# A change to a kernel

A Trainium2 kernel in Tile for eight cores. Each change is traced through the code before it is run; then its result is given, and at the end why.

## The inputs

From the reference program:

~~~python
D_MODEL = 1024
BATCH = 1
SEQ = 512
DEPTH = 2
N_MEM = 256
EPS = 1e-6
MOBA_HEADS = 8
MOBA_HEAD_DIM = 64
MOBA_BLOCK = 256
MOBA_TOPK = 3
MOBA_Q_CHUNK = 64
A_WIDTH = MOBA_HEADS * MOBA_HEAD_DIM
POOL_WINDOWS = (2, 4, 8, 16)
POOL_GROUP = 128
POOL_WIDTH = POOL_GROUP * len(POOL_WINDOWS)
EV_IN = 3 * A_WIDTH + POOL_WIDTH
EV_MIX = A_WIDTH + POOL_WIDTH
SGU_GROUPS = 4
SGU_GROUP = 128
SGU_CHUNK = 128
SGU_WIDTH = SGU_GROUPS * SGU_GROUP
DN_HEADS = 4
DN_HEAD_DIM = 128
DN_WIDTH = DN_HEADS * DN_HEAD_DIM
DN_CONV = 4
DN_CHUNK = 64
OD_SPLITS = [2 * SGU_WIDTH, 2 * SGU_WIDTH + 3 * DN_WIDTH,
             2 * SGU_WIDTH + 4 * DN_WIDTH, 2 * SGU_WIDTH + 4 * DN_WIDTH + DN_HEADS]
OD_IN = 2 * SGU_WIDTH + 4 * DN_WIDTH + 2 * DN_HEADS
OD_MIX = SGU_WIDTH + DN_WIDTH
XATTN_HEADS = 4
XATTN_HEAD_DIM = D_MODEL // XATTN_HEADS
D_FF = 256 * ((8 * D_MODEL // 3 + 255) // 256)
FFN_CONV = 3
N_EVEN = (DEPTH + 1) // 2
N_ODD = DEPTH // 2
~~~

The reference program's inputs, by name, type and shape, before any split over the cores:

~~~text
x: bfloat16 [1, 512, 1024]
mem: bfloat16 [1, 256, 1024]
mem_norm: bfloat16 [1024]
norm_mix: bfloat16 [2, 1024]
norm_xattn: bfloat16 [2, 1024]
norm_ffn: bfloat16 [2, 1024]
ev_w_in: bfloat16 [1, 1024, 2048]
pool_w: bfloat16 [1, 4, 128, 128]
pool_scale: bfloat16 [1, 512]
ev_w_out: bfloat16 [1, 1024, 1024]
od_w_in: bfloat16 [1, 1024, 3080]
sgu_ln_g: bfloat16 [1, 512]
sgu_ln_b: bfloat16 [1, 512]
sgu_w: bfloat16 [1, 4, 128, 128]
sgu_b: bfloat16 [1, 4, 128]
dn_conv: bfloat16 [1, 4, 1536]
dn_a_log: bfloat16 [1, 4]
dn_dt_bias: bfloat16 [1, 4]
dn_norm_g: bfloat16 [1, 128]
od_w_out: bfloat16 [1, 1024, 1024]
xattn_wq: bfloat16 [2, 1024, 1024]
xattn_wkv: bfloat16 [2, 1024, 2048]
xattn_wo: bfloat16 [2, 1024, 1024]
ffn_w_up: bfloat16 [2, 1024, 5632]
ffn_conv: bfloat16 [2, 3, 5632]
ffn_w_down: bfloat16 [2, 2816, 1024]
final_norm: bfloat16 [1024]
~~~

## The kernel

This version passes the check below. Parts that the changes do not touch are left out, as marked.

~~~python
import numpy as np
import ml_dtypes
from concourse import mybir
import concourse.bass as bass
BF = mybir.dt.bfloat16
F32 = mybir.dt.float32
F16 = mybir.dt.float16
AF = mybir.ActivationFunctionType
ALU = mybir.AluOpType
AX = mybir.AxisListType
EPS = 1e-6
ALL8 = ("core_a", "core_b", "hbm")
G8 = [list(range(8))]
DBG = None
def input_shard_spec():
    return {"ffn_w_down": (None, ALL8, None)}
def _consts():
    i = np.arange(128)
    ident = np.eye(128)
    ones = np.ones((128, 128))
    bias = np.where(i[None, :] <= i[:, None], 0.0, -1e30)
    sl = (i[:, None] > i[None, :]) * 1.0
    su = (i[:, None] < i[None, :]) * 1.0
    ui = (i[:, None] <= i[None, :]) * 1.0
# ... lines 25 to 36 left out
def kernel(tc, ins, outs):
# ... lines 38 to 43 left out
    V, S, P, T = nc.vector, nc.scalar, nc.gpsimd, nc.tensor
    with tc.sbuf_pool(name="cst", bufs=1) as cp, tc.sbuf_pool(name="wk", bufs=1) as wp, \
# ... lines 46 to 58 left out
        NS = mybir.DependencyInfo(mybir.DependencyClass.NoSync, mybir.DependencyReason.DATA)
        SY = mybir.DependencyInfo(mybir.DependencyClass.Sync, mybir.DependencyReason.DATA)
        LNEXP, SILU, GELU = "natural_log_exp_and_others", "silu_and_others", "gelu_apprx_tanh_and_others"
        def after(a, b, kind=NS):
            tc.add_manual_dep(a.ins, b.ins.name, kind, reason="order")
        def preload(name, prev=None):
            p = S.preload_act_table_set(name)
            if prev is not None:
                after(p, prev)
            return p
        wz = cp.tile([128, 512], BF, name="wz")
        V.memset(wz[:], 0.0)
        pwarm = pp.tile([128, 512], F32, name="pwarm", tag="warm", bufs=1)
        def warm(n):
            for _ in range(n):
                T.matmul(pwarm[:], lhsT=wz[:, 0:128], rhs=wz[:], start=True, stop=True)
        def psf(name):
            return pp.tile([128, 512], F32, name=name, tag="ps", bufs=7)
        def psb(name):
            return pp.tile([128, 1024], BF, name=name, tag="ps", bufs=7)
        def psh(name):
            return pp.tile([128, 1024], F16, name=name, tag="ps", bufs=7)
# ... lines 81 to 83 left out
        gall = cp.tile([16, 128], BF, name="gall")
        cb = cp.tile([128, 3, 128], BF, name="cb")
        sl_(out=cb[:], in_=cb_d[:].rearrange("p (a n) -> p a n", a=3))
        sl_(out=gall[:, :], in_=ins["norm_mix"][:, :].rearrange("l (k f) -> (l k) f", f=128))
        identb, onesb, mbias = [cb[:, k, :] for k in range(3)]
        xnat = [wp.tile([128, 2, 1024], BF, name=f"xnat{t}", tag=f"pay{t}", bufs=1) for t in range(2)]
# ... lines 90 to 93 left out
        wa = ep.tile([128, 8, 128], BF, name="wa")
        wb = ep.tile([128, 8, 128], BF, name="wb")
# ... lines 96 to 100 left out
        cf = cp.tile([128, 2, 128], F32, name="cf")
        ld(out=cf[:], in_=cf_d[:].rearrange("p (a n) -> p a n", a=2))
        uif, idf = cf[:, 0, :], cf[:, 1, :]
        memn = ep.tile([128, 2, 1024], BF, name="memn")
        ld(out=memn[:], in_=ins["mem"][0].rearrange("(t p) n -> p t n", p=128))
        NG = 74
        galb = cp.tile([NG, 128], BF, name="galb")
        gl(out=galb[0:8, :], in_=ins["mem_norm"][:].rearrange("(k f) -> k f", f=128))
        gl(out=galb[73:74, :], in_=ins["pool_scale"][:, bass.ds(gp_hd * 128, 128)])
        pw = ep.tile([64, 128], BF, name="pw")
        pwf = ins["pool_w"][0].rearrange("g c d -> (g c) d")
        gl(out=pw[:], in_=pwf[bass.ds(g64, 64), :])
        band = cp.tile([128, 3, 128], F16, name="band")
# ... lines 114 to 125 left out
        def load_wkv(l):
            w = ep.tile([128, 8, 256], BF, name=f"wkv{l}")
            src = ins["xattn_wkv"][l].rearrange("(k p) n -> p k n", p=128)
            ld(out=w[:, :, 0:128], in_=src[:, :, bass.ds(pid * 128, 128)])
            ld(out=w[:, :, 128:256], in_=src[:, :, bass.ds(pid * 128 + 1024, 128)])
            wkv.append(w)
        load_wkv(0)
        evo = wp.tile([128, 2, 1024], BF, name="evo", tag="ag0", bufs=1)
        evo_p, wo_a = evo[:, 0, :], evo[0:64, 1, :]
        ld(out=evo_p, in_=ins["ev_w_out"][0][bass.ds(hd * 128 + 512, 128), :])
        wo_m0 = cp.tile([128, 1024], F16, name="wo_m0")
        ld(out=wo_a, in_=ins["ev_w_out"][0][bass.ds(c64, 64), :])
        chh = cp.tile([128, 4, 128], F16, name="chh")
        ld(out=chh[:], in_=ch_d[:].rearrange("p (a n) -> p a n", a=4))
        ident, ones, nsl, ui = [chh[:, k, :] for k in range(4)]
        xown = wp.tile([64, 1024], BF, name="xown", tag="act", bufs=1)
# ... lines 142 to 144 left out
        def load_xattn(l):
            wq[l] = cp.tile([128, 8, 1024], BF, name=f"wq{l}", tag="wq", bufs=1)
            wox[l] = cp.tile([128, 8, 1024], BF, name=f"wox{l}", tag="wox", bufs=1)
            r = []
            for k in range(0, 8, 2):
                r.append(ld(out=wq[l][:, k:k + 2, :], in_=ins["xattn_wq"][l].rearrange("(k p) n -> p k n", p=128)[:, k:k + 2, :]))
            for k in range(0, 8, 2):
                r.append(ld(out=wox[l][:, k:k + 2, :], in_=ins["xattn_wo"][l].rearrange("(k p) n -> p k n", p=128)[:, k:k + 2, :]))
            return r
        wup, wdn = [None, None], [None, None]
        def load_ffn(l):
            wup[l] = cp.tile([128, 8, 2, 352], BF, name=f"wup{l}", tag="wup", bufs=1)
            wdn[l] = cp.tile([128, 3, 1024], BF, name=f"wdn{l}", tag="wdn", bufs=1)
            src = ins["ffn_w_up"][l].rearrange("(k p) n -> p k n", p=128)
            r = []
            for q in range(2):
                r.append(ld(out=wup[l][:, :, q, :], in_=src[:, :, bass.ds(pid * 352 + 2816 * q, 352)]))
            r.append(ld(out=wdn[l][:, 0:2, :], in_=ins["ffn_w_down"][l][0:256, :].rearrange("(k p) n -> p k n", p=128)))
            r.append(ld(out=wdn[l][0:96, 2, :], in_=ins["ffn_w_down"][l][256:352, :]))
            return r
        fcr = cp.tile([12, 352], BF, name="fcr")
        ld(out=fcr[:], in_=ins["ffn_conv"][:, :, :].rearrange("l j (q n) -> (l j q) n", q=2)[:, bass.ds(pid * 352, 352)])
        load_xattn(0)
        epst = cp.tile([128, 3], F32, name="epst")
        V.memset(epst[:, 0:1], EPS)
        V.memset(epst[:, 1:2], 4 * EPS)
        V.memset(epst[:, 2:3], -float(np.log(16.0)))
        gcol = cp.tile([128, 16 + NG], F32, name="gcol")
        warm(8)
        pg = psb("pg")
        T.transpose(pg[:, 0:16], gall[:, :], identb[0:16, 0:16])
        V.tensor_copy(gcol[:, 0:16], pg[:, 0:16])
        G_MIX = 0
        G_MEM, G_XA, G_FF, G_FIN, G_DNC, G_DNP, G_DNG, G_PS = [16 + z for z in (0, 8, 24, 40, 48, 60, 72, 73)]
        def rsqrt_act(out, in_, scale):
            S.activation(out, in_, AF.Ln, scale=scale, bias=epst[0:out.shape[0], 0:1])
            return S.activation(out, out, AF.Exp, scale=-0.5)
        ssx = ep.tile([128, 4], F32, name="ssx")
        def sqx(t):
            junk = wp.tile([128, 1024], BF, name="junkx", tag="y", bufs=4)
            return S.activation(junk[:], xnat[t // 2][:, t % 2, :], AF.Square, accum_out=ssx[:, t:t + 1])
# ... lines 186 to 192 left out
        xT = [wp.tile([128, 4, 512], BF, name=f"xT{a}", tag=f"rc{a}", bufs=1) for a in range(2)]
        for b in range(4):
            (S.copy if b == 2 else V.tensor_copy)(xT[b // 2][:, 2 * (b % 2):2 * (b % 2) + 2, :].rearrange("p a n -> p (a n)"), psx[b][:])
        wah, wal, wbh, wbl = [ep.tile([128, 8, 128], F16, name=n) for n in ("wah", "wal", "wbh", "wbl")]
# ... lines 197 to 205 left out
        rsb = wp.tile([128, 4, 128], F32, name="rsb", tag="y", bufs=4)
        V.tensor_copy(rsb[:], ssx[:].unsqueeze(2).to_broadcast([128, 4, 128]))
        qs8 = cp.tile([128, 1], F32, name="qs8")
        V.memset(qs8[0:64, :], 0.125)
        V.memset(qs8[64:128, :], 1.0)
        ssm = ep.tile([128, 2], F32, name="ssm")
        RB = wp.tile([128, 512], F32, name="RB", tag="y", bufs=4)
        pwT = ep.tile([128, 64], F16, name="pwT")
        P.tensor_copy(wo_m0[0:64, :], wo_a)
        memT = ep.tile([128, 8, 256], F16, name="memT")
        memL = ep.tile([128, 8, 256], F16, name="memL")
        qv = ep.tile([128, 512], F32, name="qv")
        kp = ep.tile([128, 512], F32, name="kp")
        pqv, pkp = psf("pqv"), psf("pkp")
        WS = (((wah, wal), pqv), ((wbh, wbl), pkp))
        def main_mm(k, ws, ps):
            for j in range(2):
                T.matmul(ps[:], lhsT=ws[j][:, k, :], rhs=xT[k // 4][:, k % 4, :], start=(k + j == 0), stop=(k + j == 8))
# ... lines 224 to 247 left out
        st = ep.tile([128, 4, 4], F32, name="st")
# ... lines 249 to 260 left out
        vp = ep.tile([128, 4, 2, 64], F16, name="vp")
        vpl = ep.tile([128, 4, 2, 64], F16, name="vpl")
        fl = lambda a: a.rearrange("p a b c -> p (a b c)")
        pes = []
        for z, (i, n, pS) in enumerate(pSs):
            V.reduce_max(st[:, i, 1:2], pS[:, 0:n], axis=AX.X, negate=True)
            pe = ep.tile([128, 512], F16, name="pe", bufs=4)
# ... lines 268 to 276 left out
        def mem_k(l, part):
            if part == 0:
                kvs[l] = psf("pk")
            pk = kvs[l]
            for k in range(8):
                T.matmul(pk[:, 0:256], lhsT=wkv[l][:, k, 0:128], rhs=(memT, memL)[part][:, k, :], start=(k + part == 0), stop=(k == 7 and part == 1 - l))
        def mem_v(l):
            pk, pv_ = kvs[l], psf("pv_")
            if l == 0:
                rsm = wp.tile([128, 2, 128], F32, name="rsm", tag="rsm", bufs=1)
# ... lines 287 to 293 left out
            KT = F32 if l == 0 else F16
            ks = ep.tile([128, 256], KT, name=f"ks{l}")
            vs_ = ep.tile([128, 256], F16, name=f"vs_{l}")
# ... lines 297 to 300 left out
        def mem_send(l):
            KT, ks, vs_ = kvs[l]
            kt = cp.tile([128, 8, 256], KT, name=f"kt{l}")
            vt = cp.tile([128, 8, 256], F16, name=f"vt{l}")
            with tc.collective(replica_groups=G8, shared_outs=[kt[:], vt[:]], sems=2, stream="kv") as cc:
                i1 = cc.remote_dma_broadcast_einops(kt[:], ks[:], remote_sem=cc.sems[0], repeat="R p f -> S p R f")
                i2 = cc.remote_dma_broadcast_einops(vt[:], vs_[:], remote_sem=cc.sems[1], repeat="R p f -> S p R f")
                cc.wait_inc(cc.sems[0], i1, acquire=[kt[:]])
                cc.wait_inc(cc.sems[1], i2, acquire=[vt[:]])
            kv.append((kt, vt))
        RBm = ep.tile([128, 256], F32, name="RBm")
        mix = ep.tile([128, 512], F16, name="mix")
        pmix = psf("pmix")
        pTss = []
        def att_T(z):
            (i, n, pS), pe = pSs[z], pes[z]
            pT = psh("pT")
            for j in range(i + 1):
                T.transpose(pT[:, 128 * j:128 * j + 128], pe[:, 128 * j:128 * j + 128], ident)
            pTs = ep.tile([128, 512], F16, name="pTs", bufs=2)
            V.tensor_copy(pTs[:, 0:n], pT[:, 0:n])
            pTss.append(pTs)
        def att_O(z):
            i, n, pS = pSs[z]
            for j in range(i + 1):
                for y, vv in enumerate((vp, vpl)):
                    T.matmul(pmix[0:64, 128 * i:128 * i + 128], lhsT=vv[:, j, 0, :], rhs=pTss[z][:, 128 * j:128 * j + 128], start=(j + y == 0), stop=(j == i and y == 1))
# ... lines 328 to 356 left out
        for t in range(2):
            junk = wp.tile([128, 1024], BF, name="junkm", tag="y", bufs=4)
            S.activation(junk[:], memn[:, t, :], AF.Square, accum_out=ssm[:, t:t + 1])
        rsqrt_act(ssm[:], ssm[:], 1.0 / 1024)
        h = wp.tile([128, 512], F32, name="h_in", tag="h", bufs=3)
        S.copy(h[:], px[:, 0:512])
        def lastpool():
            return next(i for i in reversed(nc.cur_bb.bb.instructions) if i.engine == mybir.EngineType.Pool)
        cnt = [0]
        lastev = [None]
        def evac(out, in_):
            cnt[0] += 1
            lastev[0] = S.copy(out, in_) if cnt[0] % 2 else V.tensor_copy(out, in_)
        def H(hf):
            return slice(256 * hf, 256 * hf + 256)
        def proj_exchange(parts, nm, pre=None):
            pay = [wp.tile([128, 8, 256], F16, name=f"pay{a}" + nm, tag=f"pay{a}", bufs=1) for a in range(2)]
            rc = [wp.tile([128, 8, 256], F16, name=f"rc{a}" + nm, tag=f"rc{a}", bufs=1) for a in range(2)]
# ... lines 375 to 390 left out
        def gather(srcs, nm, dt=F16, extra=None):
            ev = [wp.tile([128, 8, 256], dt, name=f"ag{a}" + nm, tag=f"ag{a}", bufs=1) for a in range(2)]
            if extra is not None:
                srcs, ev = srcs + [extra[0]], ev + [extra[1]]
            n = len(ev)
            with tc.collective(replica_groups=G8, shared_outs=[e[:] for e in ev], sems=n) as cc:
                inc = [cc.remote_dma_broadcast_einops(ev[a][:], srcs[a], remote_sem=cc.sems[a], repeat="R p f -> S p R f") for a in range(n)]
                for a in range(n):
                    cc.wait_inc(cc.sems[a], inc[a], acquire=[ev[a][:]])
            return ev
        def r3(ap):
            return ap.rearrange("p (k t) -> p k t", t=64)
        def bc(col, hf):
            return gcol[:, col + 4 * hf:col + 4 * hf + 4].unsqueeze(2).to_broadcast([128, 4, 64])
        def b4t(ap):
            return ap.unsqueeze(1).to_broadcast([128, 4, 64])
        last = [None]
        def add_partials(rc, hprev, nm):
            pss = []
            for a in range(2):
                ps = psf("psum" + nm)
                T.matmul(ps[:, 0:256], lhsT=idf, rhs=hprev[:, H(a)], start=True, stop=False)
                pss.append(ps)
            for a in range(2):
                for r in range(8):
                    T.matmul(pss[a][:, 0:256], lhsT=ident, rhs=rc[a][:, r, :], start=False, stop=(r == 7))
            return [ps[:, 0:256] for ps in pss]
        def save(hs, nm, prev):
            h = wp.tile([128, 512], F32, name="h" + nm, tag="h", bufs=3)
            for a in range(2):
                after(V.tensor_copy(h[:, H(a)], hs[a]), prev)
            if DBG: DBG({"m0": "h_mix0"}.get(nm, "h_" + nm), h[:])
            return h
        def squares(hs, nm):
            sq = [wp.tile([128, 256], BF, name=f"sq{a}" + nm, tag=f"sq{a}", bufs=2) for a in range(2)]
            for a in range(2):
                S.activation(sq[a][:], hs[a], AF.Square)
            return sq
        def stats(sq, nm, bias=None):
            pm = psf("pm" + nm)
            for k in range(8):
                T.matmul(pm[:, 0:64], lhsT=onesb, rhs=sq[k // 4][:, 64 * (k % 4):64 * (k % 4) + 64], start=(k == 0), stop=(k == 7))
            rs = wp.tile([128, 64], F32, name="rs" + nm, tag="rs", bufs=2)
            S.activation(rs[:], pm[:, 0:64], AF.Ln, scale=1.0 / 1024, bias=epst[:, 0:1])
            last[0] = S.activation(rs[:], rs[:], AF.Exp, scale=-0.5, bias=0.0 if bias is None else bias)
            return rs
        lastq = [None]
        def xattn(l, hs, hnm):
            nm = f"x{l}"
            xh = wp.tile([128, 512], F16, name="xh" + nm, tag="xh", bufs=1)
            sq = squares(hs, nm)
            if l == 0:
                xgf = wp.tile([128, 512], F32, name="xgf" + nm, tag="xgn", bufs=2)
                xl = wp.tile([128, 512], F16, name="xl" + nm, tag="xl", bufs=1)
# ... lines 445 to 456 left out
            qT = wp.tile([128, 512], F32 if l == 0 else F16, name="qT" + nm, tag="qT", bufs=1)
            pscs = [psf("psc0"), psf("psc1")]
            def qmm(a):
                for ft in range(4):
                    for k in range(8):
                        for j, xx in enumerate(xin):
                            T.matmul(pqs[a][:, 64 * ft:64 * ft + 64], lhsT=wq[l][:, k, 128 * (4 * a + ft):128 * (4 * a + ft) + 128], rhs=xx[:, 64 * k:64 * k + 64], start=(k + j == 0), stop=(k == 7 and j == len(xin) - 1))
            sx = wp.tile([128, 8], F32, name="sx" + nm, tag="sx", bufs=2)
            pe = wp.tile([128, 512], F16, name="pex" + nm, tag="pex", bufs=2)
            def smm(a):
                V.tensor_tensor(r3(qT[:, H(a)]), r3(pqs[a][:, 0:256]), b4t(rs[:]), op=ALU.mult)
                for b in range(2):
                    o = pscs[a][64 * b:64 * b + 64, 0:256]
                    for j in range(2):
                        f = 2 * (2 * a + b) + j
                        T.matmul(o, lhsT=qT[:, 64 * f:64 * f + 64], rhs=kt[:, f, :], start=(j == 0), stop=(j == 1))
                V.reduce_max(sx[:, 2 + a:3 + a], pscs[a][:, 0:256], axis=AX.X, negate=True)
                lastq[0] = S.activation(pe[:, H(a)], pscs[a][:, 0:256], AF.Exp, bias=sx[:, 2 + a:3 + a], accum_out=sx[:, 4 + a:5 + a])
                V.reciprocal(sx[:, 6 + a:7 + a], sx[:, 4 + a:5 + a])
                V.tensor_scalar(pe[:, H(a)], pe[:, H(a)], sx[:, 6 + a:7 + a], None, op0=ALU.mult)
            pTs = [wp.tile([128, 256], F16, name=f"pTs{a}" + nm, tag=f"pTsx{a}", bufs=1) for a in range(2)]
            oT = wp.tile([128, 512], F16, name="oT" + nm, tag="oT", bufs=2)
            def tmm(a):
                pT = psh("pTx")
                for m in range(2):
                    T.transpose(pT[:, 128 * m:128 * m + 128], pe[:, 256 * a + 128 * m:256 * a + 128 * m + 128], ident)
                V.tensor_copy(pTs[a][:], pT[:, 0:256])
            def vmm(a):
                po = psf("pox")
                for fl_ in range(4):
                    b, f = fl_ // 2, 4 * a + fl_
                    for m in range(2):
                        T.matmul(po[:, 64 * fl_:64 * fl_ + 64], lhsT=vt[:, f, 128 * m:128 * m + 128], rhs=pTs[a][:, 128 * m + 64 * b:128 * m + 64 * b + 64], start=(m == 0), stop=(m == 1))
                S.copy(oT[:, H(a)], po[:, 0:256])
# ... lines 491 to 508 left out
        def norm_T(hs, gofs, nm, hnm=None, final=False):
            sq = squares(hs, nm)
            xg = wp.tile([128, 512], F32, name="xgn" + nm, tag="xgn", bufs=2)
# ... lines 512 to 515 left out
            xn = wp.tile([128, 512], F16, name="xn" + nm, tag="xn", bufs=2)
# ... lines 517 to 523 left out
            for a in range(2):
                xn = wp.tile([128, 256], F16, name=f"xn{a}" + nm, tag=f"xnh{a}", bufs=1)
# ... lines 526 to 538 left out
        fcol = cp.tile([128, 3, 12], F32, name="fcol")
        TW = (128, 128, 96)
# ... lines 541 to 546 left out
        def lm(**kw):
            m2loads.append(ld(**kw))
        odw = ins["od_w_in"][0].rearrange("(k p) n -> p k n", p=128)
        wqkv = cp.tile([128, 8, 384], BF, name="wqkv")
        wgu = cp.tile([128, 8, 128], BF, name="wgu")
        wvs = cp.tile([128, 8, 64], BF, name="wvs")
        wba = cp.tile([128, 8, 8], BF, name="wba")
        oneh = cp.tile([128, 4], F32, name="oneh")
        oneh_d = nc.inline_tensor(np.eye(4, dtype=np.float32), name="oneh")
        wo_m1 = cp.tile([128, 1024], BF, name="wo_m1")
        sguw = cp.tile([128, 128], BF, name="sguw")
        sgub = cp.tile([1, 128], BF, name="sgub")
        lng = cp.tile([128, 2, 64], BF, name="lng")
        dsc = cp.tile([128, 2, 4], BF, name="dsc")
# ... lines 561 to 578 left out
        def ag_rhs(ev, k):
            return ev[k // 4][:, :, 64 * (k % 4):64 * (k % 4) + 64]
        def p8(ap):
            return ap.rearrange("p (r t) -> p r t", r=8)
        def ffn(l, ev, nm):
            act = wp.tile([128, 3, 512], F16, name="act" + nm, tag="act", bufs=1)
            ys = {}
            def up(i, q, pu, ks):
                m = TW[i]
                for k in ks:
                    mm = T.matmul(p8(pu[0:m, :]), lhsT=wup[l][:, k, q, 128 * i:128 * i + m], rhs=ag_rhs(ev, k), start=(k == 0), stop=(k == 7))
                return mm
            def conv(i, q, pu):
                m = TW[i]
                y = wp.tile([128, 512], F32, name="y" + nm, tag="y", bufs=4)
                y2 = wp.tile([128, 512], F16, name="y2" + nm, tag="y2", bufs=4)
                c = lambda j: fcol[0:m, i, l * 6 + j * 2 + q:l * 6 + j * 2 + q + 1]
                P.memset(y[0:m, 0:2], 0.0)
                S.activation(y[0:m, 2:512], pu[0:m, 0:510], AF.Copy, scale=c(0))
                V.scalar_tensor_tensor(y[0:m, 1:512], pu[0:m, 0:511], c(1), y[0:m, 1:512], op0=ALU.mult, op1=ALU.add)
                V.scalar_tensor_tensor(y2[0:m, :], pu[0:m, :], c(2), y[0:m, :], op0=ALU.mult, op1=ALU.add)
                ys[(i, q)] = y2
            def glu(i):
                m = TW[i]
                sg = wp.tile([128, 512], F16, name="sg" + nm, tag="sg", bufs=2)
                ls = S.activation(sg[0:m, :], ys[(i, 0)][0:m, :], AF.Silu)
                V.tensor_tensor(act[0:m, i, :], sg[0:m, :], ys[(i, 1)][0:m, :], op=ALU.mult)
                return ls
# ... lines 607 to 648 left out
        dp = dpc.__enter__()
        xn, h = norm_T(hs, G_MIX + 8, "m1", "f0")
        sb = dp.tile([128, 7, 4], F32, name="sb")
        bb, xa, t1, t2, xm, al, dt_ = [sb[:, k, :] for k in range(7)]
        bg = dp.tile([128, 8], F32, name="bg")
        ebg = dp.tile([128, 8, 8], F32, name="ebg")
# ... lines 655 to 664 left out
        S.activation(t1, t1, AF.Exp, scale=-1.0)
        e0 = S.activation(t2, t2, AF.Ln, bias=1.0)
        plG = preload(GELU, e0)
        V.tensor_scalar(xm, xa, 0.0, None, op0=ALU.max)
        V.tensor_scalar(t1, t1, 1.0, None, op0=ALU.add)
        V.reciprocal(bg[:, 0:4], t1)
        V.tensor_tensor(xm, xm, t2, op=ALU.add)
# ... lines 672 to 674 left out
        dg = dp.tile([128, 3, 4, 128], F16, name="dg")
# ... lines 676 to 679 left out
        raw = dp.tile([128, 3, 515], F16, name="raw")
        P.memset(raw[:, :, 0:3], 0.0)
        lnq = dp.tile([128, 2], F32, name="lnq")
        V.memset(lnq[:, 0:1], -0.5 * float(np.log(128.0)))
        V.memset(lnq[:, 1:2], 0.0)
        qkvT = dp.tile([128, 3, 512], F16, name="qkvT")
        pjs, sqk = {}, {}
        def proj(q, ks=range(8)):
            if 0 in ks:
                pjs[q] = psf("pj")
            pj = pjs[q]
            for k in ks:
                T.matmul(p8(pj[:]), lhsT=wqkv[:, k, 128 * q:128 * q + 128], rhs=ag_rhs(ev, k), start=(k == 0), stop=(k == 7))
            if 7 not in ks:
                return
            S.copy(raw[:, q, 3:515], pj[:])
        def conv4(q, pl_):
            pcv = psf("pcv")
            for j in range(4):
                T.matmul(pcv[:], lhsT=dg[:, q, j, :], rhs=raw[:, q, j:j + 512], start=(j == 0), stop=(j == 3))
            th = wp.tile([128, 512], F32, name="th", tag="y", bufs=4)
            t_ = S.activation(th[:], pcv[:], AF.Tanh, scale=0.5)
            after(t_, pl_)
            if q < 2:
                sqk[q] = wp.tile([128, 512], BF, name=f"sqk{q}", tag="y", bufs=4)
            V.scalar_tensor_tensor(qkvT[:, q, :], th[:], 1.0, pcv[:], op0=ALU.add, op1=ALU.mult)
            if q < 2:
                V.tensor_tensor(sqk[q][:], qkvT[:, q, :], qkvT[:, q, :], op=ALU.mult)
            return t_
        r4 = lambda a: a.rearrange("p (i n) -> p i n", i=4)
        r2 = lambda a: a.rearrange("p (i n) -> p i n", i=2)
        b4 = lambda m: m.unsqueeze(1).to_broadcast([128, 4, 128])
# ... lines 712 to 715 left out
        bsel = dp.tile([128, 4, 2, 4], F32, name="bsel")
        sel = dp.tile([128, 4, 2], F32, name="sel")
        for p in range(2):
            hp = slice(64 * p, 64 * p + 64)
            for z in range(2):
                V.tensor_tensor(bsel[hp, :, z, :], ebg[hp, :, 4 * z:4 * z + 4].rearrange("p (i two) e -> p two i e", two=2)[:, p], oneh[hp, :].unsqueeze(1).to_broadcast([64, 4, 4]), op=ALU.mult)
        rd = V.tensor_reduce(sel[:], bsel[:], axis=AX.X, op=ALU.add)
        ldf = load_ffn(1)
        for d in load_xattn(1) + ldf[0:2]:
            after(d, rd, SY)
        beta, gg = sel[:, :, 0], sel[:, :, 1]
        sm = dp.tile([128, 7, 4], F32, name="sm")
        gc, egc, bgc, dlast, lastg, elast, bh = [sm[:, k, :] for k in range(7)]
        V.tensor_scalar(bh, beta, 0.5, None, op0=ALU.mult)
        ghalf = dp.tile([64, 1], F32, name="ghalf")
        V.tensor_scalar(ghalf[:], gcol[0:64, G_DNG:G_DNG + 1], 0.5, None, op0=ALU.mult)
        gbc = wp.tile([128, 4, 128], F32, name="gbc", tag="y", bufs=4)
        V.tensor_copy(gbc[:], gg.unsqueeze(2).to_broadcast([128, 4, 128]))
        gu = dp.tile([128, 512], F32, name="gu")
        vs = dp.tile([128, 4, 64], F32, name="vs")
        proj(0, range(4, 8))
        conv4(1, plG)
        pgc, pR = psf("pgc"), psf("pR")
        T.matmul(pgc[:, 0:4], lhsT=uif, rhs=gg, start=True, stop=True)
# ... lines 740 to 743 left out
        V.tensor_tensor(dlast, lastg, gc, op=ALU.subtract)
        dec = dp.tile([128, 3, 512], F32, name="dec")
# ... lines 746 to 750 left out
        set1 = []
        def lx(ins_, pl_=None):
            after(ins_, set1[-1] if set1 else pl)
            set1.append(ins_)
        m0 = dp.tile([128, 512], F32, name="m0")
        m1 = dp.tile([128, 512], F32, name="m1")
        rqh = dp.tile([128, 2, 512], F16, name="rqh")
        qn = dp.tile([128, 512], F16, name="qn")
        kn = dp.tile([128, 512], F16, name="kn")
        qd = dp.tile([128, 512], F16, name="qd")
        pns, rqk = {}, {}
        def norm_mm(q):
            pns[q] = psf("pn")
            T.matmul(pns[q][:], lhsT=onesb, rhs=sqk[q][:], start=True, stop=True)
        pgu, pvs = psf("pgu"), psf("pvs")
        def gate_mm(ks):
            for k in ks:
                T.matmul(p8(pgu[:]), lhsT=wgu[:, k, :], rhs=ag_rhs(ev, k), start=(k == 0), stop=(k == 7))
        def vs_mm(rs_):
            for r in rs_:
                o = pvs[64 * (r % 2):64 * (r % 2) + 64, 128 * (r // 2):128 * (r // 2) + 64]
                for k in range(8):
                    mm = T.matmul(o, lhsT=ev[k // 4][:, r, 64 * (k % 4):64 * (k % 4) + 64], rhs=wvs[:, k, :], start=(k == 0), stop=(k == 7))
            return mm
# ... lines 775 to 779 left out
        for q in (1, 0):
            rqk[q] = wp.tile([128, 512], F32, name=f"rqk{q}", tag="y", bufs=4)
# ... lines 782 to 785 left out
            if q:
                for i in range(4):
                    sl = slice(128 * i, 128 * i + 128)
                    V.scalar_tensor_tensor(m0[:, sl], dec[:, 0, sl], beta[:, i:i + 1], nsl, op0=ALU.mult, op1=ALU.mult)
            V.tensor_tensor((kn if q else qn)[:], qkvT[:, q, :], rqh[:, q, :], op=ALU.mult)
        lx(S.activation(egc, gc, AF.Exp))
        V.tensor_tensor(bgc, beta, egc, op=ALU.mult)
        lx(S.activation(dlast, dlast, AF.Exp))
        lx(S.activation(elast, lastg, AF.Exp))
        lx(S.activation(dec[:, 1, :], dec[:, 1, :], AF.Exp))
        P.tensor_tensor(r4(m1[:]), r4(dec[:, 1, :]), b4(ui), op=ALU.mult)
        expR = dp.tile([128, 512], F16, name="expR")
        lx(S.activation(expR[:], pR[:], AF.Exp))
        def ht(nm, a):
            return dp.tile([128, 256], F16, name=f"{nm}_{a}", tag=f"{nm[0:2]}{a}", bufs=2)
# ... lines 801 to 809 left out
        for a in range(2):
# ... lines 811 to 815 left out
            X[a] = ht("Xx0", a)
            V.tensor_tensor(r2(X[a][:]), r2(Pm[a][:]), b2(ident), op=ALU.add)
        plG2 = preload(GELU)
        after(plG2, set1[-1])
        tv = conv4(2, plG2)
        gv_ = S.activation(vs[:], pvs[:].rearrange("p (t n) -> p t n", t=4)[:, :, 0:64], AF.Gelu_apprx_tanh)
        after(gv_, plG2)
        plT = preload(LNEXP, tv)
        after(plT, gv_)
        bst = dp.tile([128, 4, 6], F32, name="bst")
        lst = dp.tile([128, 4, 2], F32, name="lst")
        for t in range(4):
            V.bn_stats(bst[:, t, :], vs[:, t, :])
            V.bn_aggr(lst[:, t, :], bst[:, t, :])
        gst = dp.tile([128, 8, 8], F32, name="gst")
# ... lines 831 to 833 left out
        kvb = dp.tile([128, 4, 2, 128], F16, name="kvb")
        kd = dp.tile([128, 512], F16, name="kd")
        qkT = dp.tile([128, 512], F16, name="qkT")
        kb = lambda c: c.unsqueeze(2).to_broadcast([128, 4, 128])
        def fill(n):
            if n == 1:
                pqk = psf("pqk")
                for i in range(4):
                    sl = slice(128 * i, 128 * i + 128)
                    T.matmul(pqk[:, sl], lhsT=kn[:, sl], rhs=qn[:, sl], start=True, stop=True)
                V.tensor_tensor(qkT[:], pqk[:], m1[:], op=ALU.mult)
                P.tensor_tensor(qd[:], qn[:], expR[:], op=ALU.mult)
            elif n == 0:
                pkn = psh("pkn")
                for i in range(4):
                    sl = slice(128 * i, 128 * i + 128)
                    T.transpose(pkn[:, sl], kn[:, sl], ident)
                knn = dp.tile([128, 512], F16, name="knn")
                S.copy(knn[:], pkn[:, 0:512])
                P.tensor_tensor(kvb[:, :, 1, :], r4(knn[:]), kb(bgc), op=ALU.mult)
                P.tensor_tensor(r4(kd[:]), r4(knn[:]), kb(dlast), op=ALU.mult)
            elif n == 3:
                pst = psb("pst")
                T.transpose(pst[:, 0:128], sguw[:], identb)
                V.tensor_tensor(wsT[:], pst[:, 0:128], ui, op=ALU.mult)
            elif n == 2:
                pvn = psh("pvn")
                for i in range(4):
                    sl = slice(128 * i, 128 * i + 128)
                    T.transpose(pvn[:, sl], qkvT[:, 2, sl], ident)
                vnn = dp.tile([128, 512], F16, name="vnn")
                S.copy(vnn[:], pvn[:, 0:512])
                P.tensor_tensor(kvb[:, :, 0, :], r4(vnn[:]), kb(bh), op=ALU.mult)
            if n < 4:
                gate_mm(range(2 * n, 2 * n + 2))
        wsT = dp.tile([128, 128], F16, name="wsT")
        mix2 = dp.tile([128, 512], F16, name="mix2")
        sl2 = lambda i: slice(128 * i, 128 * i + 128)
        sge = [None]
        def sgu_stats():
            sg_ = dp.tile([128, 4, 4], F32, name="sg_")
            ssum = dp.tile([128, 2, 4, 8], F32, name="ssum")
            def fold(src, w):
                z = ssum[:, w]
                P.tensor_tensor(z, src[:, 0:4], src[:, 4:8], op=ALU.add)
                P.tensor_tensor(z[:, 0:2], z[:, 0:2], z[:, 2:4], op=ALU.add)
                P.tensor_tensor(z[:, 0], z[:, 0], z[:, 1], op=ALU.add)
                return z[:, 0, :].rearrange("p (t s) -> p s t", s=2)
            sums = fold(gst[:], 0)
            P.tensor_scalar(sg_[:, 0, :], sums[:, 0], 0.125, None, op0=ALU.mult)
            dm = dp.tile([128, 8, 8], F32, name="dm")
            dmt = dm[:].rearrange("p r (t s) -> p r t s", s=2)
            gv = gst[:].rearrange("p r (t s) -> p r t s", s=2)
            P.tensor_tensor(dmt[:, :, :, 0], gv[:, :, :, 0], sg_[:, 0, :].unsqueeze(1).to_broadcast([128, 8, 4]), op=ALU.subtract)
            P.tensor_tensor(dmt[:, :, :, 1], dmt[:, :, :, 0], dmt[:, :, :, 0], op=ALU.mult)
            dsum = fold(dm[:], 1)
            P.tensor_tensor(sg_[:, 1, :], sums[:, 1], dsum[:, 1], op=ALU.add)
            after(S.activation(sg_[:, 3, :], sg_[:, 1, :], AF.Ln, scale=0.125, bias=epst[:, 0:1]), plT)
            sge[0] = S.activation(sg_[:, 3, :], sg_[:, 3, :], AF.Exp, scale=-0.5)
            vh = dp.tile([128, 4, 64], F32, name="vh")
            bt = lambda c: c.unsqueeze(2).to_broadcast([128, 4, 64])
            bn = lambda c: c.unsqueeze(1).to_broadcast([128, 4, 64])
            P.tensor_tensor(vh[:], vs[:], bt(sg_[:, 0, :]), op=ALU.subtract)
            P.tensor_tensor(vh[:], vh[:], bt(sg_[:, 3, :]), op=ALU.mult)
            P.tensor_tensor(vh[:], vh[:], bn(lng[:, 0, :]), op=ALU.mult)
            P.tensor_tensor(vb[:], vh[:], bn(lng[:, 1, :]), op=ALU.add)
        vb = dp.tile([128, 4, 64], F16, name="vb")
        for stp in range(6):
            p1s, p2s = [], []
            for a in range(2):
# ... lines 904 to 909 left out
                Q2 = ht(f"Qm{stp + 1}", a)
                (V.tensor_copy if stp < 2 else S.copy)(Q2[:], p2[:, 0:256])
                Qm[a] = Q2
                if stp < 5:
                    P2 = ht(f"Pm{stp + 1}", a)
                    V.tensor_copy(P2[:], p2[:, 256:512])
                    Pm[a] = P2
            if stp == 2:
                sgu_stats()
            fill(stp)
            for a in range(2):
                p3 = psf("p3")
                for i in range(2):
                    T.matmul(p3[:, sl2(i)], lhsT=ident, rhs=X[a][:, sl2(i)], start=True, stop=False)
                    T.matmul(p3[:, sl2(i)], lhsT=Qm[a][:, sl2(i)], rhs=X[a][:, sl2(i)], start=False, stop=True)
                X2 = ht(f"Xx{stp + 1}", a)
                (S.copy if a == 0 else V.tensor_copy)(X2[:], p3[:, 0:256])
                X[a] = X2
        def sgu_mm():
            psg = psf("psg")
            for t in range(4):
                o = psg[64:128, 128 * t:128 * t + 128]
                T.matmul(o, lhsT=vb[:, t, :], rhs=wsT[:], start=True, stop=False)
                T.matmul(o, lhsT=onesb[0:1, 0:64], rhs=sgub[:], start=False, stop=True)
            V.tensor_tensor(mix2[64:128, :], gu[64:128, :], psg[64:128, :], op=ALU.mult)
        def pon_mm(a):
            T.matmul(pon[:, H(a)], lhsT=onesb, rhs=osq[:, H(a)], start=True, stop=True)
            after(S.activation(ro[0:64, H(a)], pon[0:64, H(a)], AF.Ln, scale=1.0 / 128, bias=epst[0:64, 0:1]), plF)
            S.activation(ro[0:64, H(a)], ro[0:64, H(a)], AF.Exp, scale=-0.5)
            V.tensor_tensor(mix2[0:64, H(a)], t5[:, H(a)], ro[0:64, H(a)], op=ALU.mult)
        XS = lambda i: X[i // 2][:, sl2(i % 2)]
        pu_, pwn, pwT = psf("pu_"), psf("pwn"), psf("pwT")
        uh = dp.tile([128, 3, 128], F16, name="uh")
        wn = dp.tile([128, 2, 128], F16, name="wn")
        Gn = dp.tile([128, 2, 128], F16, name="Gn")
        wT = dp.tile([128, 512], F16, name="wT")
        vn = dp.tile([128, 512], F16, name="vn")
# ... lines 947 to 953 left out
        for i in range(1, 4):
            T.matmul(pwT[:, sl2(i)], lhsT=kvb[:, i, 1, :], rhs=XS(i), start=True, stop=True)
        V.tensor_copy(vn[:, 0:128], pu_[:, 0:128])
        after(S.copy(fl2(wn[:]), pwn[:, 0:256]), sge[0])
        cu = V.tensor_copy(fl2(uh[:]), pu_[:, 128:512])
        for d in ldf[2:]:
            after(d, cu, SY)
        Sb = dp.tile([128, 3, 128], F16, name="Sb")
        Sf = dp.tile([128, 2, 128], F32, name="Sf")
        poT, pon = psf("poT"), psf("pon")
        osq = wp.tile([128, 512], BF, name="osq", tag="xh", bufs=1)
        t5 = wp.tile([64, 512], F32, name="t5", tag="y", bufs=4)
        ro = wp.tile([128, 512], F32, name="ro", tag="y", bufs=4)
# ... lines 967 to 969 left out
        lw = S.copy(wT[:, 128:512], pwT[:, 128:512])
# ... lines 971 to 975 left out
        plG3 = preload(GELU, lw)
        after(plG3, sge[0])
        thg = wp.tile([128, 512], F32, name="thg", tag="y", bufs=4)
        g2 = S.activation(gu[64:128, :], pgu[64:128, :], AF.Gelu_apprx_tanh)
        after(g2, plG3)
        g1 = S.activation(thg[0:64, :], pgu[0:64, :], AF.Tanh, scale=0.5)
        after(g1, plG3)
        plF = preload(LNEXP, g1)
        after(plF, g2)
        V.scalar_tensor_tensor(thg[0:64, :], thg[0:64, :], 1.0, pgu[0:64, :], op0=ALU.add, op1=ALU.mult)
        def state_step(i):
            ps = psf("pss")
            T.matmul(ps[:, 0:128], lhsT=kd[:, 128 * i:128 * i + 128], rhs=uh[:, i - 1, :], start=True, stop=False)
            T.matmul(ps[:, 0:128], lhsT=Gn[:, i - 1, :], rhs=Sb[:, i - 1, :], start=False, stop=True)
            V.scalar_tensor_tensor(Sb[:, i, :], Sf[:, i - 1, :], elast[:, i:i + 1], ps[:, 0:128], op0=ALU.mult, op1=ALU.add)
            if i < 2:
                V.scalar_tensor_tensor(Sf[:, i, :], Sf[:, i - 1, :], elast[:, i:i + 1], ps[:, 0:128], op0=ALU.mult, op1=ALU.add)
        def vn_step(i):
            pws = psf("pws")
            T.matmul(pws[:, 0:128], lhsT=wT[:, sl2(i)], rhs=Sb[:, i - 1, :], start=True, stop=True)
            V.tensor_tensor(vn[:, sl2(i)], uh[:, i - 1, :], pws[:, 0:128], op=ALU.subtract)
        def out_step(i):
            sl = sl2(i)
            if i:
                T.matmul(poT[:, sl], lhsT=Sb[:, i - 1, :], rhs=qd[:, sl], start=True, stop=False)
            T.matmul(poT[:, sl], lhsT=vn[:, sl], rhs=qkT[:, sl], start=(i == 0), stop=True)
        def out_half(a):
            S.activation(osq[:, H(a)], poT[:, H(a)], AF.Square)
            V.scalar_tensor_tensor(t5[:, H(a)], poT[0:64, H(a)], ghalf[0:64, :], thg[0:64, H(a)], op0=ALU.mult, op1=ALU.mult)
# ... lines 1005 to 1012 left out
        sgu_mm()
# ... lines 1014 to 1017 left out
        warm(1)
        pon_mm(1)
        warm(4)
        if DBG: DBG("mix2", mix2[:])
        rc = proj_exchange([(lambda ft: wo_m1[:, 128 * ft:128 * ft + 128], mix2[:])], "m1")
        warm(3)
        hs = add_partials(rc, h, "m1")
        hs = xattn(1, hs, "m1")
        xn, h = norm_T(hs, G_FF + 8, "f1", "x1")
        preload(SILU, last[0])
# ... lines 1028 to 1031 left out
        xn, _ = norm_T(hs, G_FIN, "fin", final=True)
        fos = []
        for j in range(2):
# ... lines 1035 to 1039 left out
            fo = wp.tile([128, 256], BF, name=f"fo{j}")
# ... lines 1041 to 1050 left out
~~~

## The check

Each version is built for the chip and then run in the instruction-level simulator with its race detector on. The run must end, and the outputs must be finite and agree with the reference within bounds. A version can fail by a data race, a semaphore race, a deadlock, NaN or inf, wrong values, a read of memory that it has not written, or a refusal by the build. The simulator fills memory that was never written with NaN and refuses most reads of bytes that still belong to an earlier tile. Tile gives a tile its slot at its first write; tiles of one tag take their slots in the order in which the code first writes them, while other ready work may be reordered; a deadlock over slots is found when the kernel is built.

## Change 1, to the kernel above

~~~diff
--- before.py
+++ after.py
@@ -693,11 +693,26 @@
             if 7 not in ks:
                 return
             S.copy(raw[:, q, 3:515], pj[:])
+        def sigmoid(out, zs, last_=None):
+            for d, z, c in zs:
+                S.activation(d, z, AF.Exp, scale=-c)
+            P.tensor_scalar(out, out, 1e30, None, op0=ALU.min)
+            S.activation(out, out, AF.Ln, bias=1.0)
+            return S.activation(out, out, AF.Exp, scale=-1.0)
+        def cubic(dst, src, w):
+            S.activation(dst, src, AF.Square)
+            V.tensor_scalar(dst, dst, 0.044715, 1.0, op0=ALU.mult, op1=ALU.add)
+            V.tensor_tensor(dst, dst, src, op=ALU.mult)
+        GS = 2.0 * float(np.sqrt(2.0 / np.pi))
         def conv4(q, pl_):
             pcv = psf("pcv")
             for j in range(4):
                 T.matmul(pcv[:], lhsT=dg[:, q, j, :], rhs=raw[:, q, j:j + 512], start=(j == 0), stop=(j == 3))
             th = wp.tile([128, 512], F32, name="th", tag="y", bufs=4)
+            if q == 2:
+                t_ = sigmoid(th[:], [(th[:], pcv[:], 1.0)])
+                V.tensor_tensor(qkvT[:, q, :], th[:], pcv[:], op=ALU.mult)
+                return t_
             t_ = S.activation(th[:], pcv[:], AF.Tanh, scale=0.5)
             after(t_, pl_)
             if q < 2:
@@ -725,10 +740,7 @@
             after(d, rd, SY)
         beta, gg = sel[:, :, 0], sel[:, :, 1]
         sm = dp.tile([128, 7, 4], F32, name="sm")
-        gc, egc, bgc, dlast, lastg, elast, bh = [sm[:, k, :] for k in range(7)]
-        V.tensor_scalar(bh, beta, 0.5, None, op0=ALU.mult)
-        ghalf = dp.tile([64, 1], F32, name="ghalf")
-        V.tensor_scalar(ghalf[:], gcol[0:64, G_DNG:G_DNG + 1], 0.5, None, op0=ALU.mult)
+        gc, egc, bgc, dlast, lastg, elast, _ = [sm[:, k, :] for k in range(7)]
         gbc = wp.tile([128, 4, 128], F32, name="gbc", tag="y", bufs=4)
         V.tensor_copy(gbc[:], gg.unsqueeze(2).to_broadcast([128, 4, 128]))
         gu = dp.tile([128, 512], F32, name="gu")
@@ -793,7 +805,6 @@
         lx(S.activation(dlast, dlast, AF.Exp))
         lx(S.activation(elast, lastg, AF.Exp))
         lx(S.activation(dec[:, 1, :], dec[:, 1, :], AF.Exp))
-        P.tensor_tensor(r4(m1[:]), r4(dec[:, 1, :]), b4(ui), op=ALU.mult)
         expR = dp.tile([128, 512], F16, name="expR")
         lx(S.activation(expR[:], pR[:], AF.Exp))
         def ht(nm, a):
@@ -807,6 +818,11 @@
             Qm[a] = ht("Qm0", a)
             V.tensor_tensor(Qm[a][:], pkk[:, 0:256], m0[:, H(a)], op=ALU.mult)
         vs_mm(range(4, 8))
+        pv64 = pvs[:].rearrange("p (t n) -> p t n", t=4)[:, :, 0:64]
+        sv = wp.tile([128, 4, 64], F32, name="sv", tag="y", bufs=4)
+        cubic(vs[:], pv64, 64)
+        sigmoid(sv[:], [(sv[:], vs[:], GS)])
+        V.tensor_tensor(vs[:], sv[:], pv64, op=ALU.mult)
         for a in range(2):
             pQt = psh("pQt")
             for i in range(2):
@@ -815,13 +831,7 @@
             V.tensor_copy(Pm[a][:], pQt[:, 0:256])
             X[a] = ht("Xx0", a)
             V.tensor_tensor(r2(X[a][:]), r2(Pm[a][:]), b2(ident), op=ALU.add)
-        plG2 = preload(GELU)
-        after(plG2, set1[-1])
-        tv = conv4(2, plG2)
-        gv_ = S.activation(vs[:], pvs[:].rearrange("p (t n) -> p t n", t=4)[:, :, 0:64], AF.Gelu_apprx_tanh)
-        after(gv_, plG2)
-        plT = preload(LNEXP, tv)
-        after(plT, gv_)
+        conv4(2, None)
         bst = dp.tile([128, 4, 6], F32, name="bst")
         lst = dp.tile([128, 4, 2], F32, name="lst")
         for t in range(4):
@@ -837,6 +847,7 @@
         kb = lambda c: c.unsqueeze(2).to_broadcast([128, 4, 128])
         def fill(n):
             if n == 1:
+                P.tensor_tensor(r4(m1[:]), r4(dec[:, 1, :]), b4(ui), op=ALU.mult)
                 pqk = psf("pqk")
                 for i in range(4):
                     sl = slice(128 * i, 128 * i + 128)
@@ -863,13 +874,18 @@
                     T.transpose(pvn[:, sl], qkvT[:, 2, sl], ident)
                 vnn = dp.tile([128, 512], F16, name="vnn")
                 S.copy(vnn[:], pvn[:, 0:512])
-                P.tensor_tensor(kvb[:, :, 0, :], r4(vnn[:]), kb(bh), op=ALU.mult)
+                P.tensor_tensor(kvb[:, :, 0, :], r4(vnn[:]), kb(beta), op=ALU.mult)
             if n < 4:
                 gate_mm(range(2 * n, 2 * n + 2))
         wsT = dp.tile([128, 128], F16, name="wsT")
         mix2 = dp.tile([128, 512], F16, name="mix2")
         sl2 = lambda i: slice(128 * i, 128 * i + 128)
         sge = [None]
+        def gate_acts():
+            gsg = wp.tile([128, 512], F32, name="gsg", tag="y", bufs=4)
+            cubic(gu[64:128, :], pgu[64:128, :], 512)
+            sigmoid(gsg[:], [(gsg[0:64, :], pgu[0:64, :], 1.0), (gsg[64:128, :], gu[64:128, :], GS)])
+            V.tensor_tensor(gu[:], gsg[:], pgu[:], op=ALU.mult)
         def sgu_stats():
             sg_ = dp.tile([128, 4, 4], F32, name="sg_")
             ssum = dp.tile([128, 2, 4, 8], F32, name="ssum")
@@ -888,7 +904,7 @@
             P.tensor_tensor(dmt[:, :, :, 1], dmt[:, :, :, 0], dmt[:, :, :, 0], op=ALU.mult)
             dsum = fold(dm[:], 1)
             P.tensor_tensor(sg_[:, 1, :], sums[:, 1], dsum[:, 1], op=ALU.add)
-            after(S.activation(sg_[:, 3, :], sg_[:, 1, :], AF.Ln, scale=0.125, bias=epst[:, 0:1]), plT)
+            S.activation(sg_[:, 3, :], sg_[:, 1, :], AF.Ln, scale=0.125, bias=epst[:, 0:1])
             sge[0] = S.activation(sg_[:, 3, :], sg_[:, 3, :], AF.Exp, scale=-0.5)
             vh = dp.tile([128, 4, 64], F32, name="vh")
             bt = lambda c: c.unsqueeze(2).to_broadcast([128, 4, 64])
@@ -917,6 +933,8 @@
             if stp == 2:
                 sgu_stats()
             fill(stp)
+            if stp == 3:
+                gate_acts()
             for a in range(2):
                 p3 = psf("p3")
                 for i in range(2):
@@ -927,14 +945,13 @@
                 X[a] = X2
         def sgu_mm():
             psg = psf("psg")
+            T.matmul(psg[64:128, :].rearrange("p (t n) -> p t n", t=4), lhsT=onesb[0:1, 0:64], rhs=sgub[:].unsqueeze(1).to_broadcast([1, 4, 128]), start=True, stop=False)
             for t in range(4):
-                o = psg[64:128, 128 * t:128 * t + 128]
-                T.matmul(o, lhsT=vb[:, t, :], rhs=wsT[:], start=True, stop=False)
-                T.matmul(o, lhsT=onesb[0:1, 0:64], rhs=sgub[:], start=False, stop=True)
+                T.matmul(psg[64:128, 128 * t:128 * t + 128], lhsT=vb[:, t, :], rhs=wsT[:], start=False, stop=(t == 3))
             V.tensor_tensor(mix2[64:128, :], gu[64:128, :], psg[64:128, :], op=ALU.mult)
         def pon_mm(a):
             T.matmul(pon[:, H(a)], lhsT=onesb, rhs=osq[:, H(a)], start=True, stop=True)
-            after(S.activation(ro[0:64, H(a)], pon[0:64, H(a)], AF.Ln, scale=1.0 / 128, bias=epst[0:64, 0:1]), plF)
+            S.activation(ro[0:64, H(a)], pon[0:64, H(a)], AF.Ln, scale=1.0 / 128, bias=epst[0:64, 0:1])
             S.activation(ro[0:64, H(a)], ro[0:64, H(a)], AF.Exp, scale=-0.5)
             V.tensor_tensor(mix2[0:64, H(a)], t5[:, H(a)], ro[0:64, H(a)], op=ALU.mult)
         XS = lambda i: X[i // 2][:, sl2(i % 2)]
@@ -960,29 +977,19 @@
             after(d, cu, SY)
         Sb = dp.tile([128, 3, 128], F16, name="Sb")
         Sf = dp.tile([128, 2, 128], F32, name="Sf")
-        poT, pon = psf("poT"), psf("pon")
+        poTs, pon = [psf("poT"), None], psf("pon")
         osq = wp.tile([128, 512], BF, name="osq", tag="xh", bufs=1)
         t5 = wp.tile([64, 512], F32, name="t5", tag="y", bufs=4)
         ro = wp.tile([128, 512], F32, name="ro", tag="y", bufs=4)
         pss = psf("pss")
         T.matmul(pss[:, 0:128], lhsT=kd[:, 0:128], rhs=vn[:, 0:128], start=True, stop=True)
         V.tensor_copy(Sb[:, 0, :], pss[:, 0:128])
-        lw = S.copy(wT[:, 128:512], pwT[:, 128:512])
+        S.copy(wT[:, 128:512], pwT[:, 128:512])
         pG = psf("pG")
         for i in range(2):
             T.matmul(pG[:, sl2(i)], lhsT=wn[:, i, :], rhs=kd[:, 128 + 128 * i:256 + 128 * i], start=True, stop=True)
         V.tensor_scalar(fl2(Gn[:]), pG[:, 0:256], -1.0, None, op0=ALU.mult)
         V.tensor_copy(Sf[:, 0, :], pss[:, 0:128])
-        plG3 = preload(GELU, lw)
-        after(plG3, sge[0])
-        thg = wp.tile([128, 512], F32, name="thg", tag="y", bufs=4)
-        g2 = S.activation(gu[64:128, :], pgu[64:128, :], AF.Gelu_apprx_tanh)
-        after(g2, plG3)
-        g1 = S.activation(thg[0:64, :], pgu[0:64, :], AF.Tanh, scale=0.5)
-        after(g1, plG3)
-        plF = preload(LNEXP, g1)
-        after(plF, g2)
-        V.scalar_tensor_tensor(thg[0:64, :], thg[0:64, :], 1.0, pgu[0:64, :], op0=ALU.add, op1=ALU.mult)
         def state_step(i):
             ps = psf("pss")
             T.matmul(ps[:, 0:128], lhsT=kd[:, 128 * i:128 * i + 128], rhs=uh[:, i - 1, :], start=True, stop=False)
@@ -996,12 +1003,16 @@
             V.tensor_tensor(vn[:, sl2(i)], uh[:, i - 1, :], pws[:, 0:128], op=ALU.subtract)
         def out_step(i):
             sl = sl2(i)
+            if i == 2:
+                poTs[1] = psf("poT")
+            poT = poTs[i // 2]
             if i:
                 T.matmul(poT[:, sl], lhsT=Sb[:, i - 1, :], rhs=qd[:, sl], start=True, stop=False)
             T.matmul(poT[:, sl], lhsT=vn[:, sl], rhs=qkT[:, sl], start=(i == 0), stop=True)
         def out_half(a):
+            poT = poTs[a]
             S.activation(osq[:, H(a)], poT[:, H(a)], AF.Square)
-            V.scalar_tensor_tensor(t5[:, H(a)], poT[0:64, H(a)], ghalf[0:64, :], thg[0:64, H(a)], op0=ALU.mult, op1=ALU.mult)
+            V.scalar_tensor_tensor(t5[:, H(a)], poT[0:64, H(a)], gcol[0:64, G_DNG:G_DNG + 1], gu[0:64, H(a)], op0=ALU.mult, op1=ALU.mult)
         state_step(1)
         vn_step(1)
         out_step(0)
@@ -1010,12 +1021,11 @@
         out_step(1)
         out_half(0)
         vn_step(3)
-        sgu_mm()
         out_step(2)
         pon_mm(0)
         out_step(3)
         out_half(1)
-        warm(1)
+        sgu_mm()
         pon_mm(1)
         warm(4)
         if DBG: DBG("mix2", mix2[:])
~~~

### Trace

1. Hunks in order.
 - Helpers `sigmoid` (ScalarE, GpSimd, ScalarE) and `cubic` (ScalarE, two VectorE ops) are added, with constant `GS`. `conv4(2)` takes a sigmoid path over `th` (tag "y") and `pcv`.
 - `bh` and `ghalf` go; the seventh `sm` slice is unnamed.
 - The `m1` product on GpSimd leaves the Exp chain.
 - After `vs_mm(range(4, 8))`, `sv` (tag "y") and the new GELU over `pvs` and `vs` arrive.
 - `plG2`, `gv_`, `plT` and `tv` go.
 - `m1` reappears in `fill(1)`.
 - `kb(bh)` becomes `kb(beta)`; `gate_acts` is defined with `gsg` (tag "y").
 - The statistics Ln loses its edge to `plT`.
 - `gate_acts()` runs at `stp == 3`.
 - `sgu_mm` starts with one bias matmul over the bank, then four accumulating ones; `pon_mm` loses its edge to `plF`.
 - `poT` becomes two tiles; `lw`, `plG3`, `thg`, `g1`, `g2`, `plF` go.
 - `out_step` and `out_half` choose a `poT`; `t5` reads `gcol` and `gu`.
 - `sgu_mm()` moves after `out_half(1)` and `warm(1)` goes.

2. Does the algebra still give the same numbers? For v, the old path wrote `(tanh(x/2)+1)*x`, twice silu, and `bh` was half of `beta`. The new path writes `x*sigmoid(x)` and multiplies by `beta`, so the factor agrees. For the gate, `thg*ghalf` carried 2 and 0.5; now `gu[0:64]` is silu and the scalar is the full `gcol` column. Q and K keep Tanh and their factor of two. Every scale matches.

3. Is the GELU right? `cubic` makes `x*(1+0.044715*x*x)`: Square into `dst`, multiply-add, then times `src`. `sigmoid` then uses exp of `-GS` times that, with `GS` equal to 2*sqrt(2/pi). The tanh form 0.5x(1+tanh u) equals x*sigmoid(2u), so the identity holds. For x = -6 the inner value is about -15.7, and the exponent is about 25, far below fp32 overflow. Ln of 1+e followed by Exp of the negative gives 1/(1+e).

4. Could the GpSimd clamp touch PSUM or unwritten bytes? `P.tensor_scalar(out, out, 1e30, None, op0=ALU.min)` has SBUF on both sides: `th`, `sv` or `gsg`. In `gate_acts` it covers all 128 partitions; the two Exps before it write `gsg[0:64]` and `gsg[64:128]`, 512 columns each. The single-op form already occurs in `sgu_stats` with a multiply. Each VectorE product has one PSUM input: `src` in `cubic`, `pcv`, `pv64`, `pgu`. The Trainium skill's PSUM page allows at most one tensor input from PSUM, and the limit is kept.

5. Are `pvs` and `pgu` complete when read? `vs_mm(range(4, 8))` stands immediately before `cubic(vs[:], pv64, 64)`, and the earlier rows precede it only in unseen lines 775 to 779; the old GELU read the same columns after the same call. For `pgu`, `fill(0)` issues k = 0, 1, `fill(1)` k = 2, 3, `fill(2)` k = 4, 5 and `fill(3)` k = 6, 7 with stop. `gate_acts()` follows `fill(3)`. First, middle and last trips check.

6. Can a name be stale or missing? `plT`, `plF`, `thg`, `ghalf`, `bh`, `tv`, `lw` have no remaining printed reader: the Ln edges lost them, and the lines formerly hidden around them appear in the diff. `conv4(2, None)` returns before `after(t_, pl_)`. `sge[0]` is still set in `sgu_stats`. `m1` is written at the top of `fill(1)` before the `qkT` product reads it, and `dec[:, 1, :]` is read after its Exp.

7. Does dropping preloads leave a wrong activation table? The new functions are Exp, Ln and Square. The Trainium skill's ScalarE page says a load is placed by the compiler before each activation that needs one, and the removed edges were only NoSync order. Data waits are separate, tracked through the tiles. A bad order would cost a table load.

8. Do "y" slots run out? Order of first writes: `rqk1`, `rqk0`, `sv`, `th` of q = 2, `gsg`, `t5`, `ro`, with four slots. `rqk` is consumed before `qn` and `kn`; `sv` ends at the `vs` product, `th` at the `qkvT` product, and `gsg` at the `gu` product. So when `t5` is written at `out_half(0)` and `ro` at `pon_mm(0)`, the preceding holders have their last readers earlier in code. No holder before `t5` waits on a later tile of the tag.

9. Could the GpSimd queue close a cycle? Its order in the code is `sv` clamp, `th` clamp, the statistics exchange of lines 831 to 833 (left out), the `fill(0)` and `fill(1)` products, `sgu_stats`, the `fill(2)` product, then the `gsg` clamp. The gate's clamp stands behind `sgu_stats`, which waits for `gst` and for ScalarE's Ln/Exp. Those depend on `vs` and the peers' sends, none of which needs `gsg`. The wait is long but one way.

10. PSUM: seven "ps" slots. `pgu` now ends at step 3 rather than in the tail, freeing one. `poTs[1]` is first written at `out_step(2)`; `poTs[0]`'s last readers are in `out_half(0)`, earlier. At that point only the `pss`/`pws` temporaries and any late `pwT` reader share the pool. `pon` takes its slot at `pon_mm(0)` and `psg` after `out_half(1)`. Indices agree: i = 0, 1 use columns 0 to 255 of tile 0; i = 2, 3 use 256 to 511 of tile 1, exactly `H(0)` and `H(1)`.

11. Does the reworked `psg` group accumulate properly? The bias matmul writes partitions 64 to 127, 4 x 128 = 512 columns with start, so both quadrants are cleared once and every column's bit is set. Each of the four following matmuls uses start=False, and adds. Before, each t had its own start; now no second start clears anything. Only t = 3 has stop, which the Trainium skill's PSUM page says has no observable effect. The operand `sgub[:].unsqueeze(1).to_broadcast([1, 4, 128])` is a stride-0 moving read of one partition, K = 1 against `onesb[0:1, 0:64]`; 512 columns fit one bank.

12. Is the late `sgu_mm` ahead of its readers? It writes `mix2[64:128, :]`; `pon_mm` writes `mix2[0:64]`. `proj_exchange` reads `mix2[:]` after both. `gu[64:128]` is complete from `gate_acts`, and `vb` and `wsT` from steps 2 and 3.

13. Weighing: no step reaches a failure. The riskiest new access is the bank-wide bias matmul with columns accumulated onto it and one stop, closed by the single start=True over all 512 columns. Next comes the in-place sigmoid on a half-and-half `gsg`, closed by both Exps covering all partitions. The forecast is a pass, with some doubt left for builder treatment of the broadcast operand and partial stop.

Verdict before the run: it passes the check (chance of passing: 83 in 100).

### Result

The version produced NaN or inf.

~~~text
concourse.bass_interp.WorkerFailure: Worker process crashed during simulation: 1 (exit code 1), 2 (exit code 1), 3 (exit code 1), 4 (exit code 1), 5 (exit code 1), 6 (exit code 1), 7 (exit code 1), 8 (exit code 1)
Worker 1 raised bass_rust.NonfiniteError: dt.float32@vs_1339_set:[[256, 128], [1, 256]]_acted has 6 nonfinite elements, 0.018310546875%
(The other workers' errors are in this exception's `raised`, and on stderr.)
~~~

## Trying a fix

Worker 1 reports 6 nonfinite elements in a 128 by 256 fp32 access named after `vs`; 6/32768 is 0.0183 percent. The other workers' messages are cut. The likely instruction is the first Exp of the new `sigmoid`, which reads `vs` and writes `sv`: a left-over byte or bad matmul would hardly spoil six scattered elements. Its exponent is GS*|x|*(1+0.044715*x*x) for negative x. Step 3 tried only x = -6, about 25; at x = -10.2 it is about 92, past fp32's limit near 88.7. Exp gives inf, and the `ALU.min` with 1e30 comes one instruction too late. The change set this off by replacing GELU. A repair must bound Exp's input. Doing it in `sigmoid` on VectorE, which reads PSUM, also covers `pcv`, `pgu` and `gu`.

~~~diff
--- before.py
+++ after.py
@@ -696,6 +696,6 @@
         def sigmoid(out, zs, last_=None):
             for d, z, c in zs:
-                S.activation(d, z, AF.Exp, scale=-c)
-            P.tensor_scalar(out, out, 1e30, None, op0=ALU.min)
+                V.tensor_scalar(d, z, -60.0 / c, None, op0=ALU.max)
+                S.activation(d, d, AF.Exp, scale=-c)
             S.activation(out, out, AF.Ln, bias=1.0)
             return S.activation(out, out, AF.Exp, scale=-1.0)
~~~

The exponent is now at most 60, so Exp stays near 1.1e26 and Ln and the final Exp are finite; beyond the bound the sigmoid is about 1e-26, nothing at the tolerance. The late clamp is redundant and goes. Each new VectorE op has one tensor input and writes the same bytes in SBUF, so slot order is unchanged. What remains is a fault behind this one, such as the bank-wide bias matmul in `sgu_mm`, which the run may not have reached. Chance of passing: 82 in 100.

The patched version stopped with an error in the simulator.

~~~text
concourse.bass_interp.WorkerFailure: Worker process crashed during simulation: 1 (exit code 1), 2 (exit code 1), 3 (exit code 1), 4 (exit code 1), 5 (exit code 1), 6 (exit code 1), 7 (exit code 1), 8 (exit code 1)
Worker 1 raised AssertionError: Valid range for Ln on the Scalar Engine is [-1.8446744073709552e19, 1.8446744073709552e19], got 1.7452426e22
(The other workers' errors are in this exception's `raised`, and on stderr.)
~~~

### A second try, on top of the first

The first try removed the nonfinite Exp result: no inf or NaN is reported now, and the run stops at an Ln. Its bound was too loose for the next instruction, though. Ln accepts up to 1.8446744e19, which is 2^64 or about e^44.4, and worker 1 got 1.7452426e22, about e^51.2. That fits `S.activation(out, out, AF.Ln, bias=1.0)` in `sigmoid`: a bound of 60 lets Exp hand on up to 1.1e26. Change 1 had the same fault behind the first, since its clamp at 1e30 also lies above 2^64. The other workers' errors are cut. The repair must keep 1 + exp(y) below 2^64, so y below 44.36, for all three calls. Lowering the one bound to 40 does that, with exp(40) near 2.4e17.

~~~diff
--- before.py
+++ after.py
@@ -696,5 +696,5 @@
         def sigmoid(out, zs, last_=None):
             for d, z, c in zs:
-                V.tensor_scalar(d, z, -60.0 / c, None, op0=ALU.max)
+                V.tensor_scalar(d, z, -40.0 / c, None, op0=ALU.max)
                 S.activation(d, d, AF.Exp, scale=-c)
             S.activation(out, out, AF.Ln, bias=1.0)
~~~

Ln now sees at most about 2.4e17, a factor of 78 below its limit, at `th`, `sv` and `gsg` alike. Below the bound the sigmoid is held at about 4e-18, so even an input of -100 gives a product near -4e-16, far under the tolerance. Only a constant changes, so no tile, slot or order does. The remaining doubt is the code after this Ln, `gate_acts`, the shared `psg` group and the two `poT` tiles, which no run has shown to pass. Chance of passing: 86 in 100.

The patched version passed the check.

The pass confirms that a bound of 40 ends both stops; no run tested the `pcv` and `pgu` clamps alone, and the patched version was not run on a chip. The second message names no tile, so it does not show which of the three calls stopped at its Ln. It cures the fault and gives up three GpSimd clamps for four VectorE ones. "far under the tolerance" quotes no printed bound. `S.activation(t1, t1, AF.Exp, scale=-1.0)` is also an Exp with no printed clamp, though a reciprocal and not an Ln follows on `t1`; its input is set in left-out lines and deserves a look.

## Why change 1 failed

Two rules decide the case, and both are the simulator's, shown by its messages. An activation's own result must be finite, so a later `min` comes too late. An Ln input must lie within 2^64 in size, so, unless the Exp's result is itself clamped within that, the bound on the argument has to satisfy the Ln after the Exp as well: with `bias=1.0`, an exponent below about 44.36.

The passing kernel was protected by `Gelu_apprx_tanh`, applied straight to `pvs` and `pgu`, and by `Tanh` on `pcv` and `pgu`: none of them wrote an exponential out or fed one to an Ln.

On a chip (not run) the later `min` turns an infinity into 1e30; what Ln gives for 1e30, above its valid range, nothing printed shows.

The trace in hindsight. Step 3 went wrong. It tested one value, "For x = -6 the inner value is about -15.7, and the exponent is about 25, far below fp32 overflow", and took that as the range. The arithmetic at -6 is right, but nothing printed bounds `pvs`, and the growth is cubic.

The code carried the warning. A clamp at 1e30 acts only when the exponent exceeds about 69, so it is of use only for very large results, and it stands after the Exp, where an infinity would already exist. Step 4 quoted that clamp and checked its memory and legality, not why it was there, whether it came early enough, or whether 1e30 suited the Ln that takes it. The limit that the second run printed lies below 1e30, so the clamp does not suit the simulator's Ln.

Step 2 compared scales, which do agree, so the replacement of the bounded Tanh by an unbounded Exp passed unnoticed. The silu calls on `pcv` and `pgu` had the same unguarded form; no run shows whether their inputs reach the limit. The patched version bounds them too.

To carry over. When a saturating activation is rebuilt from Exp and Ln, find the input at which the exponent passes about 88, and the lower one at which the Ln input passes 2^64, an exponent of about 44. Unless the input is known to stay short of the first, clamp the argument before the Exp, since a clamp on its result comes after the simulator's finiteness check; unless it is known to stay short of the second, clamp the argument or the Exp's result so that the Ln input stays within 2^64.
